# A change to a kernel

A Trainium2 kernel in raw Bass. Each change is traced through the code before it is run; then its result is given, and at the end why.

## The inputs

From the reference program:

~~~python
D_MODEL = 1024
BATCH = 1
SEQ = 256
DEPTH = 2
MEM_LEN = 256
HEAD_DIM = 64
LRU_WIDTH = 256
LRU_BLOCKS = 4
LRU_BLOCK = LRU_WIDTH // LRU_BLOCKS
CONV_WIDTH = 4
LRU_C = 8.0
FOX_HEADS = 8
FOX_WIDTH = FOX_HEADS * HEAD_DIM
RET_HEADS = 4
RET_WIDTH = RET_HEADS * HEAD_DIM
MIX_WIDTH = LRU_WIDTH + FOX_WIDTH + RET_WIDTH
SPLIT_SIZES = (LRU_WIDTH, LRU_WIDTH, FOX_WIDTH, FOX_WIDTH, FOX_WIDTH, FOX_HEADS, RET_WIDTH, RET_WIDTH, RET_WIDTH, RET_WIDTH)
IN_WIDTH = sum(SPLIT_SIZES)
CROSS_HEADS = 4
CROSS_HEAD_DIM = D_MODEL // CROSS_HEADS
D_FF = ((8 * D_MODEL + 3 * 256 - 1) // (3 * 256)) * 256
Q_BLOCK = 128
RET_CHUNK = 128
ROPE_THETA = 10000.0
EPS = 1e-6
NSA_HEADS = 8
NSA_KV_HEADS = 2
CMP_LEN = 32
CMP_STRIDE = 16
CMP_HIDDEN = 256
SLC_LEN = 64
SLC_TOPN = 16
NSA_WINDOW = 512
FORCE_SCORE = 1e4
SB_HEADS = 4
SWA_HEADS = 4
SWA_KV_HEADS = 2
SWA_WINDOW = 128
NUM_BUCKETS = 32
MAX_DISTANCE = 128
N_BIAS_HEADS = NSA_HEADS + SWA_HEADS
D_FF_2 = 2816
NORM_EPS = 1e-6
def setup_inputs(seed=0):
    out = dict(first_inputs(seed))
    for name, value in second_inputs(seed + 1).items():
        if name != "x":
            out[name + "_2"] = value
    return out
def setup_inputs(seed=0):
    import zlib
    import numpy as np
    out = dict(_drawn_inputs(seed))
    spreads = {}
    factors = {'post_mix_g': 2.709,
     'b_rg': 8.0,
     'b_ig': 8.0,
     'pre_cross_g': 3.152,
     'post_cross_g': 2.76,
     'pre_ffn_g': 2.673,
     'post_ffn_g': 3.909,
     'ffn1_norm_2': 8.0,
     'mix_norm_2': 8.0,
     'nsa_q_norm_2': 8.0,
     'nsa_k_norm_2': 8.0,
     'nsa_cmp_k_w1_2': 2.901,
     'nsa_cmp_k_w2_2': 2.865,
     'swa_q_norm_2': 8.0,
     'swa_k_norm_2': 8.0,
     'swa_sinks_2': 42.338,
     'ffn2_norm_2': 8.0}
    for name, (base, spread) in spreads.items():
        noise = np.random.default_rng([zlib.crc32(name.encode()), seed]).standard_normal(out[name].shape)
        drawn = base * np.exp(spread * noise) if base else spread * noise
        out[name] = __import__('jax').numpy.asarray(drawn.astype(out[name].dtype))
    for name, factor in factors.items():
        out[name] = (out[name] * factor).astype(out[name].dtype)
    return out
~~~

## The kernel

This version passes the check below. Parts that the changes do not touch are left out, as marked.

~~~python
import numpy as np
import concourse.bass as bass
from concourse import mybir
F32 = mybir.dt.float32
F32R = mybir.dt.float32r
BF16 = mybir.dt.bfloat16
I32 = mybir.dt.int32
ACT = mybir.ActivationFunctionType
ALU = mybir.AluOpType
AX = mybir.AxisListType
P = 128
D = 1024
KT = D // P
S = 256
ST = S // P
DEPTH = 2
HD = 64
EPS = 1e-6
# ... lines 19 to 45 left out
def columns(**widths):
    at, out = 0, {}
# ... lines 48 to 60 left out
class Signal:
    def __init__(self, nc, name, step=1):
        self.sem, self.step, self.n = nc.alloc_semaphore(name), step, 0
    def at(self, n):
        assert n > 0
        return self.sem, self.step * n
    def next(self):
        self.n += 1
        return self.sem, self.step
    def last(self):
        return self.at(self.n)
def build(nc, A):
    T, AC, V, G, SY = nc.tensor, nc.scalar, nc.vector, nc.gpsimd, nc.sync
# ... lines 74 to 100 left out
    sq = sb("sq", [P, KT, S])
# ... lines 102 to 105 left out
    root, rinv = sb("root", [P, 2, S]), sb("rinv", [P, 2, S])
    scale, scale_col = sb("scale", [P, S]), sb("scale_col", [P, 4])
# ... lines 108 to 113 left out
    avg = sb("avg", [P, P])
# ... lines 115 to 123 left out
    bank = [nc.alloc_psum_tensor(f"bank{i}", [P, 512], F32)[:, :] for i in range(8)]
    two = lambda b: b.rearrange("p (a s) -> p a s", a=2)
    dense = [two(bank[0]), two(bank[1])]
    acc = [two(bank[i]) for i in range(2, 6)]
    misc = [two(bank[6]), two(bank[7])]
    flat = lambda t: t.rearrange("p a s -> p (a s)")
    root_f, rinv_f = flat(root), flat(rinv)
    eps, one = eps_t[:, 0:1], eps_t[:, 1:2]
    scale_2 = scale.unsqueeze(1).broadcast_to([P, 2, S])
    c = lambda name: con[:, CON[name]]
    small_1 = lambda name: small[:, SM1[name]]
# ... lines 135 to 169 left out
    zt, spt = ([t[:, 384 * h:384 * (h + 1)] for h in range(4)] for t in (zts, spts))
    sig = lambda name, step=1: Signal(nc, name, step)
    loaded = [sig(f"loaded{r}", 16) for r in range(RING)]
    hi_done, lo_done, half_used = sig("hi_done"), sig("lo_done"), sig("half_used")
    got_con, got_x, got_mem, got_pos = (sig(n, 16) for n in ("got_con", "got_x", "got_mem", "got_pos"))
    got_small, got_bias, wrote_vec, got_table = (
        sig(n, 16) for n in ("got_small", "got_bias", "wrote_vec", "got_table"))
    skewed = sig("skewed", 16)
    stored = sig("stored", 16)
# ... lines 179 to 187 stand in the diff
    proj_out, rows_out, kv_out, cross_out = (sig(n) for n in ("proj_out", "rows_out", "kv_out", "cross_out"))
    f_read, f_abs, f_exp, f_min, f_ln, c_ready, c_made, c_read = (
        sig(n) for n in ("f_read", "f_abs", "f_exp", "f_min", "f_ln", "c_ready", "c_made", "c_read"))
    conv_made, lru_gated, lam_ln, lam_scaled, decay_made, root_in, gelu_made, lru_made, lru_hi = (
        sig(n) for n in ("conv_made", "lru_gated", "lam_ln", "lam_scaled", "decay_made", "root_in", "gelu_made",
                         "lru_made", "lru_hi"))
    scores_made, scores_read, max_made, exp_made, probs_made, turned, probT_made, probT_made2, values_made = (
        sig(n) for n in ("scores_made", "scores_read", "max_made", "exp_made", "probs_made", "turned",
                         "probT_made", "probT_made2", "values_made"))
    scores_low, scores_high, values_low, values_high = (
        sig(n) for n in ("scores_low", "scores_high", "values_low", "values_high"))
    y_hi_made, y_made = sig("y_hi_made"), sig("y_made")
    scores_side, values_side = (scores_low, scores_high), (values_low, values_high)
    sel_scores_made, win_scores_made, sel_read, win_read, nsa_values_low, nsa_values_high, nsa_hi, nsa_y = (
        sig(n) for n in ("sel_scores_made", "win_scores_made", "sel_read", "win_read",
                         "nsa_values_low", "nsa_values_high", "nsa_hi", "nsa_y"))
    nsa_values_side = (nsa_values_low, nsa_values_high)
    swa_scores_low, swa_scores_high, swa_values_low, swa_values_high, swa_hi, swa_y, sb_values_low, sb_values_high = (
        sig(n) for n in ("swa_scores_low", "swa_scores_high", "swa_values_low", "swa_values_high", "swa_hi", "swa_y",
# ... lines 207 to 210 left out
        sig(n) for n in ("rot_turned", "rot_made", "ret_scores", "ret_decayed", "ret_values", "ret_copied",
                         "ret_mean", "ret_centred", "ret_squared"))
    ret_var, ret_rooted, ret_gate, ret_normed, ret_hi, ret_made = (
        sig(n) for n in ("ret_var", "ret_rooted", "ret_gate", "ret_normed", "ret_hi", "ret_made"))
    wg_ready, mix_out, mix_rows, head_sq, head_mean, head_root, head_normed = (
        sig(n) for n in ("wg_ready", "mix_out", "mix_rows", "head_sq", "head_mean", "head_root", "head_normed"))
    blocks_copied, blocks_made, cmp_hi, cmp_split, cmp_hidden, cmp_turned, cmp_copied, cmp_made, cmp_out = (
        sig(n) for n in ("blocks_copied", "blocks_made", "cmp_hi", "cmp_split", "cmp_hidden", "cmp_turned", "cmp_copied", "cmp_made",
                         "cmp_out"))
    kc_mean, kc_root, kc_normed, gate_made, gate_copied, gate_turned, gate_ready, gates_out = (
        sig(n) for n in ("kc_mean", "kc_root", "kc_normed", "gate_made", "gate_copied", "gate_turned", "gate_ready",
                         "gates_out"))
    mix_read7 = sig("mix_read7")
    sb_scores, sb_abs, sb_ln, sb_strict, sb_sums, sb_less, sb_w, sb_hi, sb_y = (
        sig(n) for n in ("sb_scores", "sb_abs", "sb_ln", "sb_strict", "sb_sums", "sb_less", "sb_w",
                         "sb_hi", "sb_y"))
    branch_gate, branch_read, branch_sum, merged_hi, merged = (
        sig(n) for n in ("branch_gate", "branch_read", "branch_sum", "merged_hi", "merged"))
    def slot_end(name):
        return half_used.at(2 * SLOT_AT[name] + 2)
    def down_end(f, b):
        if b % 2 == 0:
            return down_made.at(2 * f + b // 2 + 1)
        return half_used.at(2 * SLOT_AT[(f, "down", 0)] + FT * (b + 1) // HK)
    def wo_end(block, l, b):
        return half_used.at(2 * SLOT_AT[(block, l, "wo2")] + b + 1)
    def norm_no(L, k, add=False):
        n = 1 + 6 * L + 2 * k + add if L < DEPTH else 1 + 6 * DEPTH + 3 * (L - DEPTH) + k
        return n if n > 1 else 0
    added = [norm_no(L, k, True) for L in range(DEPTH) for k in range(3)]
    by_pairs = [norm_no(L, k) for L in range(DEPTH) for k in (1, 2)] + [norm_no(DEPTH, 0)]
    def sums_before(n):
        return 3 * n - len([a for a in added if a < n]) - 3 * len([a for a in by_pairs if a < n])
    def tensor_program():
# ... lines 245 to 248 left out
        def keep_busy(n, free, out):
            if free:
                T.wait_ge(*free)
            for _ in range(n):
                T.matmul(out[:, 0, :], ones.bitcast(BF16)[:, 0:P], ones.bitcast(BF16), start=True, stop=True)
# ... lines 254 to 262 left out
        def pair_of_squares(n, b):
            T.wait_ge(*squared.at(4 * n + b + 1))
            for k in (2 * b, 2 * b + 1):
                m = T.matmul(misc[0][:, 0, :], avg, sq[:, k, :], start=k == 0, stop=k == KT - 1, skip_group_check=True)
            if b == 3:
                m.then_inc(*mean_made.next())
# ... lines 269 to 304 left out
        def out_by_halves(at, out, parts, ready, then=None):
            for i in range(4):
                if ready[i]:
                    T.wait_ge(*ready[i])
# ... lines 309 to 317 left out
        def mean_square(n, out):
            T.wait_ge(*summed.at(sums_before(n) + 3))
            for k in range(2):
                m = T.matmul(out, avg, sq[:, k, :], start=k == 0, stop=k == 1)
            return m
        def norm_scale(n, by_rows=False):
            if n == 0:
                T.wait_ge(*consts_set.at(5))
            m = mean_square(n, misc[0][:, 0, :])
            if by_rows:
                for rt in range(ST):
                    for k in range(2):
                        m = T.matmul(misc[1][:, 0, rt:rt + 1], sq[:, k, rt * P:(rt + 1) * P], avg[:, 0:1],
                                     start=k == 0, stop=k == 1)
            m.then_inc(*mean_made.next())
        def norm_add(n):
            for b, ready in ((0, summed.at(sums_before(n) + 2)), (3, squared.at(4 * n + 4))):
                T.wait_ge(*ready)
# ... lines 336 to 341 stand in the diff
        def causal_turn(dst, src):
            for to, frm in ((0, S), (1, 0), (2, P)):
                m = T.transpose(dst[:, to * P:(to + 1) * P], src[:, frm:frm + P], c("ident"))
            return m
        def first_weights(name):
            return lo_done.at(2 * SLOT_AT[name] + 1)
        def ffn(f, fed, n, then):
            slot_T((f, "gate", 0), dense[0], xn_hi, xn_lo, fed=fed, squares=n if n in by_pairs else None)
            if n not in by_pairs:
                norm_scale(n)
# ... lines 352 to 370 left out
        for L in range(DEPTH):
# ... lines 372 to 377 left out
            for n, name in enumerate(["fk0", "fk1", "rq", "rk", "rg", "lx", "ly"]):
                T.wait_ge(*proj_out.at(9 * L + n + 1))
                slot_T(at(name), dense[n % 2], xn_hi, xn_lo)
                if L == 0 and n == 0:
                    T.wait_ge(*got_bias.at(3))
                    T.matmul(bank[5][0:12, 0:VEC], tbl34, onehot, start=True, stop=True).then_inc(*vec_made.next())
                    mean_square(1, misc[0][:, 0, :]).then_inc(*mean_made.next())
# ... lines 385 to 495 left out
            def cross_values(h):
# ... lines 497 to 499 left out
                for dt in range(2):
                    for kt in range(2):
                        m = T.matmul(misc[h % 2][:, dt, :], mem_kv[4 + h][:, kt, dt * P:(dt + 1) * P],
                                     fox_probT[h][:, kt * S:(kt + 1) * S], start=kt == 0, stop=kt == 1)
                m.then_inc(*values_made.next())
            for h in range(4):
                cross_scores(h)
            cross_turn(0)
            for h in range(3):
                cross_turn(h + 1)
                cross_values(h)
            cross_values(3)
            T.wait_ge(*y_made.at(8 * L + 6))
# ... lines 513 to 523 stand in the diff
            ffn(DEPTH + 2 * l, 3 * L, norm_no(L, 0), at("nq0"))
            def project(n, form=slot_T, **how):
                if n == 8:
                    T.wait_ge(*mix_out.at(7 * l + 7))
                elif n == 9:
                    T.wait_ge(*mix_rows.at(3 * l + 1))
                else:
                    T.wait_ge(*mix_out.at(7 * l + n - 1))
                form(at(("nq0", "nq1", "nk", "nc", "sq", "sk", "wq", None, "nv", "sv")[n]), dense[n % 2], xn_hi, xn_lo, **how)
            slot_T(at("nq0"), dense[0], xn_hi, xn_lo, fed=3 * L + 1)
            norm_scale(norm_no(L, 1), True)
# ... lines 535 to 599 left out
            T.matmul(misc[0][:, 1, 0:N_CMP], c("blk"), k_root, start=True, stop=True).then_inc(*kc_mean.next())
# ... lines 601 to 650 left out
            def nsa_turn(n):
# ... lines 652 to 661 left out
                T.transpose(bank[6][0:N_CMP, P:S], sel[:, CL], c("ident")).then_inc(*turned.next())
            def nsa_values(p):
# ... lines 664 to 669 left out
                for b in range(2):
                    for kt, cols, frm in ((0, slice(0, S), slice(0, S)), (1, slice(P, S), slice(S, S + P))):
                        for n in (0, 1):
                            v = proj[:, 8, kt, b * P + n * HD:b * P + (n + 1) * HD]
                            T.matmul(bank[7][group_rows(n), cols], v, probT[n][:, b, frm], start=b == kt == 0, stop=False,
                                     skip_group_check=True)
# ... lines 676 to 778 left out
    def scalar_program():
        own = sig("act_own")
        def split_hi(name, parts=(0, 1)):
            for m in [2 * SLOT_AT[name] + part for part in parts]:
# ... lines 783 to 785 left out
                AC.activation(w_hi[m % RING], raw[m % RING], ACT.Copy).then_inc(*hi_done.next())
# ... lines 787 to 791 left out
        def square_pair(src, b):
            AC.activation(sq[:, pair_of(b), :], src, ACT.Square).then_inc(*squared.next())
        def in_pair(i, gain, b):
# ... lines 795 to 798 left out
            AC.activation(xn_hi[:, 2 * b, :], x[:, 2 * b, :], ACT.Copy, scale=gain[:, 2 * b:2 * b + 1])
            AC.activation(xn_hi[:, 2 * b + 1, :], x[:, 2 * b + 1, :], ACT.Copy, scale=gain[:, 2 * b + 1:2 * b + 2]
                          ).then_inc(*in_hi.next())
        def norm_in(i, gain, pairs=range(4)):
            if 0 in pairs:
                load_sqrt()
            for b in pairs:
                in_pair(i, gain, b)
                square_pair(x[:, pair_of(b), :], b)
        def norm_scale(n, by_rows=False):
            AC.wait_ge(*mean_made.at(n + 1))
            i = AC.activation(root[:, 0, :], misc[0][:, 0, :], ACT.Sqrt, bias=eps)
# ... lines 811 to 828 stand in the diff
        def ffn(f, i, gain, n, pairs, beside):
            def silu(j):
                AC.wait_ge(*gate_read.at(FB * f + j + 1))
                AC.activation(act_t, act_t, ACT.Silu).then_inc(*silu_made.next())
            def hidden(j):
                AC.wait_ge(*up_read.at(FB * f + j + 1))
                AC.activation(hid_hi[:, 2 * j:2 * j + 2, :], act_t, ACT.Copy).then_inc(*hid_hi_made.next())
            norm_in(i, gain, pairs)
            ahead((f, "gate", 0))
            norm_scale(n)
# ... lines 839 to 854 left out
        def memory_step(name):
# ... lines 856 to 859 left out
            elif name == "fk1":
                AC.wait_ge(*vec_made.at(1))
                AC.activation(vec_sb, bank[5][0:12, 0:VEC], ACT.Copy, scale=8.0).then_inc(*vec_copied.next())
                AC.wait_ge(*mean_made.at(2))
                AC.activation(root[:, 1, :], misc[0][:, 0, :], ACT.Sqrt, bias=eps).then_inc(*rooted.next())
            elif name in ("rq", "rk", "rg", "lx"):
                b = ("rq", "rk", "rg", "lx").index(name)
                AC.wait_ge(*mem_normed.at(b + 1))
                AC.activation(mem_hi[:, pair_of(b), :], xn[:, pair_of(b), :], ACT.Copy).then_inc(*mem_hi_done.next())
# ... lines 869 to 872 left out
        for L in range(DEPTH):
# ... lines 874 to 876 left out
            if L:
                AC.wait_ge(*small_ready.at(L))
# ... lines 879 to 884 left out
            def out_rows(n, name):
                AC.wait_ge(*slot_end(at(name)))
# ... lines 887 to 891 left out
            AC.activation(f8[:, 1, :], f8[:, 0, :], ACT.Abs, bias=small[0:8, SM1["fox_b"]]).then_inc(*f_abs.next())
            AC.activation(stat[:, 0, 0:2], small_1("lam"), ACT.Abs).then_inc(*own.next())
            AC.wait_ge(*f_abs.last())
            AC.activation(f8[:, 1, :], f8[:, 1, :], ACT.Exp, scale=-1.0).then_inc(*f_exp.next())
            AC.wait_ge(*own.last())
            AC.activation(stat[:, 0, 0:2], stat[:, 0, 0:2], ACT.Exp, scale=-1.0).then_inc(*own.next())
            AC.wait_ge(*f_exp.last())
            AC.activation(f8[:, 1, :], f8[:, 1, :], ACT.Ln, bias=one[0:8]).then_inc(*f_ln.next())
            AC.wait_ge(*own.last())
            AC.activation(stat[:, 0, 0:2], stat[:, 0, 0:2], ACT.Ln, bias=one).then_inc(*lam_ln.next())
# ... lines 902 to 907 left out
            def read_memory_slot(n):
                AC.wait_ge(*slot_end(at(f"ck{n}" if n < 4 else f"cv{n - 4}")))
                AC.activation(mem_kv[n], dense[n % 2], ACT.Copy).then_inc(*kv_out.next())
# ... lines 911 to 932 left out
            AC.activation(y_hi[:, 0:2, :], lru_h, ACT.Copy).then_inc(*lru_hi.next())
# ... lines 934 to 941 left out
            def fox_copy(h):
# ... lines 943 to 945 left out
                AC.activation(fox_probT[h % 4][:, 0:384], fox_bank(h)[:, 0:384], ACT.Copy).then_inc(*probT_made.next())
            def fox_out(p):
                for side in values_side:
                    AC.wait_ge(*side.at(4 * L + p + 1))
                AC.activation(y_hi[:, 2 + p, :], misc[p % 2][:, 0, :], ACT.Copy).then_inc(*y_hi_made.next())
# ... lines 951 to 972 left out
            AC.activation(root_f, bank[7], ACT.Sqrt, bias=eps).then_inc(*ret_rooted.next())
# ... lines 974 to 977 left out
            AC.activation(y_hi[:, 6:8, :], lru_u, ACT.Copy).then_inc(*ret_hi.next())
# ... lines 979 to 988 left out
            def cross_exps(h):
                s4 = fox_stat(h)
                AC.wait_ge(*max_made.at(head + h + 1))
                for rt in range(2):
                    i = AC.activation(fox_logit[h][:, rt * S:(rt + 1) * S], acc[h][:, rt, :], ACT.Exp,
                                      bias=s4[:, 1, rt:rt + 1], scale=0.0625, accum_out=s4[:, 2, rt:rt + 1])
                i.then_inc(*exp_made.next())
            def cross_copy(h):
                AC.wait_ge(*turned.at(head + h + 1))
                AC.activation(fox_probT[h], flat(acc[h]), ACT.Copy).then_inc(*probT_made.next())
            def cross_heads_out(h):
                AC.wait_ge(*values_made.at(4 * L + h + 1))
                AC.activation(y_hi[:, 2 * h:2 * h + 2, :], misc[h % 2], ACT.Copy).then_inc(*y_hi_made.next())
            for h in range(4):
                cross_exps(h)
            cross_copy(0)
            ahead(at("co0"))
            for h in range(3):
                cross_copy(h + 1)
                cross_heads_out(h)
# ... lines 1009 to 1020 stand in the diff
            if l == 0:
                AC.wait_ge(*got_small.at(L + 1))
            def next_in(i, gain, ready=None):
                def pair(b):
                    if b == 0 and ready:
                        AC.wait_ge(*ready)
                    norm_in(i, gain, range(b, b + 1))
                return pair
            if l == 0:
                ffn(DEPTH, 3 * L, next_2("ffn1"), norm_no(L, 0), range(4),
                    next_in(3 * L + 1, small_2("mix"), small_ready.at(L)))
            else:
                ffn(DEPTH + 2 * l, 3 * L, small_2("ffn1"), norm_no(L, 0), range(3, 4), next_in(3 * L + 1, small_2("mix")))
            norm_in(3 * L + 1, small_2("mix"), range(3, 4))
            def squares(n, tiles, ready):
                AC.wait_ge(*ready)
                if n >= 4:
                    AC.wait_ge(*head_mean.at(5 * l + n - 3))
                AC.activation(sq[:, 2 * (n % 4):2 * (n % 4) + tiles.shape[1], :], tiles, ACT.Square).then_inc(*head_sq.next())
            def head_norm(n, w):
# ... lines 1041 to 1043 left out
                AC.activation(root_f[:, 0:w * S], bank[4 + n % 2][:, 0:w * S], ACT.Sqrt, bias=eps).then_inc(*head_root.next())
# ... lines 1045 to 1056 left out
            def cmp_blocks(which):
                AC.wait_ge(*blocks_made.at(2 * l + which + 1))
                AC.activation(cmp_parts[which][0], blocks, ACT.Copy).then_inc(*cmp_hi.next())
            def cmp_hidden_of(which):
                AC.wait_ge(*slot_end(at(("k", "v")[which] + "1")))
# ... lines 1062 to 1066 left out
            def cmp_out_of(which):
                AC.wait_ge(*cmp_made.at(2 * l + which + 1))
                if which:
                    AC.activation(vc, misc[1][0:N_CMP, 0, 0:P], ACT.Copy).then_inc(*cmp_out.next())
                else:
                    AC.activation(kc, misc[0][:, 0, 0:N_CMP], ACT.Copy)
                    AC.activation(k_root, misc[0][:, 0, 0:N_CMP], ACT.Square).then_inc(*cmp_out.next())
            def out_rows(slot, name):
                AC.wait_ge(*slot_end(at(name)))
                for rt in range(ST):
                    i = AC.activation(proj[:, slot, rt, :], dense[slot % 2][:, rt, :], ACT.Copy,
                                      scale=scale_col[:, rt:rt + 1])
                i.then_inc(*mix_rows.next())
            ahead(at("nq0"))
            AC.wait_ge(*slot_end(at("nq0")))
# ... lines 1082 to 1103 left out
            for rt in range(ST):
                i = AC.activation(proj[:, 7, 1, rt * P:(rt + 1) * P], dense[1][:, 1, rt * P:(rt + 1) * P], ACT.Copy,
                                  scale=scale_col[:, rt:rt + 1])
# ... lines 1107 to 1118 left out
            AC.activation(k_root, misc[0][:, 1, 0:N_CMP], ACT.Sqrt, bias=eps).then_inc(*kc_root.next())
            AC.wait_ge(*gate_made.at(l + 1))
            AC.activation(gates_T, bank[5][0:24, 0:S], ACT.Copy).then_inc(*gate_copied.next())
# ... lines 1122 to 1124 left out
            for rt in range(2):
                i = AC.activation(gate24[:, rt, :], bank[5][:, S + rt * 24:S + (rt + 1) * 24], ACT.Sigmoid,
                                  scale=scale_col[:, rt:rt + 1])
            i.then_inc(*gate_ready.next())
            head = 12 * L
            def stick_exp(h):
# ... lines 1131 to 1133 left out
                AC.activation(spt[h], src, ACT.Abs, scale=0.125).then_inc(*sb_abs.next())
                AC.wait_ge(*sb_abs.last())
                AC.activation(spt[h], spt[h], ACT.Exp, scale=-1.0).then_inc(*own.next())
# ... lines 1137 to 1144 left out
            def nsa_copy(h):
# ... lines 1146 to 1151 left out
                AC.activation(probT[h % 2][:, 0, 0:384], bank[4][:, 0:384], ACT.Copy).then_inc(*probT_made.next())
            def nsa_out(p):
                for side in nsa_values_side:
                    AC.wait_ge(*side.at(4 * l + p + 1))
                AC.activation(y_hi[:, p, :], bank[7][:, 0:S], ACT.Copy).then_inc(*nsa_hi.next())
# ... lines 1157 to 1173 left out
            AC.activation(spts, spts, ACT.Ln, bias=one).then_inc(*sb_ln.next())
# ... lines 1175 to 1184 left out
            def swa_copy(h):
# ... lines 1186 to 1188 left out
                AC.activation(probT[0][:, h % 2, 0:384], bank[4][:, 0:384], ACT.Copy).then_inc(*probT_made.next())
            def swa_out(p):
                for side in swa_values_side:
                    AC.wait_ge(*side.at(2 * l + p + 1))
                AC.activation(y_hi[:, 6 + p, :], bank[6][:, 0:S], ACT.Copy).then_inc(*swa_hi.next())
# ... lines 1194 to 1198 left out
            def stick_out(h):
                for side in sb_values_side:
                    AC.wait_ge(*side.at(2 * l + h // 2 + 1))
                AC.activation(y_hi[:, 4 + h // 2, :], bank[7][:, 0:S], ACT.Copy).then_inc(*sb_hi.next())
# ... lines 1203 to 1222 left out
            for b in range(4):
# ... lines 1224 to 1228 left out
                AC.activation(merged_in_hi[:, 2 * b:2 * b + 2, :], sq[:, 0:2, :], ACT.Copy).then_inc(*merged_hi.next())
            beside = next_in(3 * L + 2, small_2("ffn2"))
# ... lines 1231 to 1236 left out
            beside = next_in(3 * (L + 1), small_2("ffn1"), small_ready.at(L + 1)) if l + 1 < DEPTH else lambda b: None
            ffn(DEPTH + 2 * l + 1, 3 * L + 2, small_2("ffn2"), norm_no(L, 2), range(3, 4), beside)
    def vector_program():
        own = sig("dve_own")
        roots = [0]
        def next_root():
            roots[0] += 1
            V.wait_ge(*rooted.at(roots[0]))
# ... lines 1245 to 1252 left out
        def low_half(lo, src, hi, ready, to):
            V.wait_ge(*ready)
            V.tensor_tensor(lo, src, hi.bitcast(F32), ALU.subtract).then_inc(*to.next())
        def add_squares(n, pairs):
            for b in pairs:
                V.wait_ge(*squared.at(4 * n + b + 1))
                if b > 1:
                    V.wait_ge(*summed.at(sums_before(n) + b - 1))
                V.tensor_tensor(sq[:, 0:2, :], sq[:, 0:2, :], sq[:, pair_of(b), :], ALU.add).then_inc(*summed.next())
        def in_pair(i, gain, b):
            V.wait_ge(*in_hi.at(4 * i + b + 1))
            for k in (2 * b, 2 * b + 1):
                m = V.scalar_tensor_tensor(xn_lo[:, k, :], x[:, k, :], gain[:, k:k + 1],
                                           xn_hi[:, k, :].bitcast(F32), ALU.mult, ALU.subtract)
            m.then_inc(*in_lo.next())
        def norm_in(i, gain, update, done=0, beside=None):
            if done:
                in_pair(i, gain, done - 1)
            for b in range(done, 5):
                if b < 4 and update:
                    update(b)
                if b > done:
                    in_pair(i, gain, b - 1)
                if b == 1 and beside:
                    split_lo(beside, (1,))
        def norm_scale(by_rows=False):
            next_root()
            V.reciprocal(scale, root[:, 0, :]).then_inc(*own.next())
# ... lines 1281 to 1304 stand in the diff
            return update
        def ffn(f, i, gain, update, done, beside):
            def silu(j):
                V.wait_ge(*slot_end((f, "gate", j)))
                if j:
                    V.wait_ge(*hid_made.at(FB * f + j))
                V.tensor_tensor(act_t, dense[0], scale_2, ALU.mult).then_inc(*gate_read.next())
            def hidden(j):
                V.wait_ge(*slot_end((f, "up", j)))
                V.wait_ge(*silu_made.at(FB * f + j + 1))
# ... lines 1315 to 1318 left out
            norm_in(i, gain, update, done)
# ... lines 1320 to 1332 left out
        def half_update(f):
            def update(b):
                V.wait_ge(*down_end(f, b))
                V.scalar_tensor_tensor(sq[:, pair_of(b), :], acc[b], 0.5, scale_2, ALU.mult, ALU.mult).then_inc(*own.next())
# ... lines 1337 to 1340 left out
        def new_small(L):
# ... lines 1342 to 1344 left out
            V.tensor_copy(small, small_next).then_inc(*small_ready.next())
            V.wait_ge(*small_ready.last())
# ... lines 1347 to 1351 left out
        def memory_step(b):
            if b == 0:
                next_root()
                V.reciprocal(rinv_f[:, 0:S], root[:, 1, :]).then_inc(*inverted.next())
                V.wait_ge(*got_con.at(1))
                V.wait_ge(*inverted.last())
# ... lines 1358 to 1366 left out
        update = None
        for L in range(DEPTH):
# ... lines 1369 to 1378 left out
            def out_T(n, name):
                V.wait_ge(*slot_end(at(name)))
# ... lines 1381 to 1391 left out
            V.wait_ge(*slot_end(at("f")))
            V.tensor_tensor(f8[:, 0, :], dense[1][0:8, 0, :], scale[0:8, :], ALU.mult).then_inc(*f_read.next())
            V.wait_ge(*f_read.last())
            V.wait_ge(*f_abs.at(L + 1))
            V.tensor_scalar(f8[:, 0, :], f8[:, 0, :], small[0:8, SM1["fox_b"]], 0.0, ALU.add, ALU.min).then_inc(*own.next())
# ... lines 1397 to 1400 left out
            V.tensor_tensor_scan(f8[:, 1, :], ones_row, f8[:, 0, :], 0.0, ALU.mult, ALU.add).then_inc(*own.next())
# ... lines 1402 to 1404 left out
            for h in range(8):
                V.wait_ge(*c_made.at(8 * L + h + 1))
                V.tensor_tensor(c_late[:, h, :], acc[h % 4][:, 0, :], c("causal"), ALU.add)
                V.tensor_tensor(c_early[:, h, :], acc[h % 4][:, 0, 0:P], c("causal")[:, P:S], ALU.add).then_inc(*c_read.next())
# ... lines 1409 to 1411 left out
            V.tensor_scalar(st(1), small_1("lam"), -1.0, 0.0, ALU.mult, ALU.max).then_inc(*own.next())
            V.wait_ge(*own.last())
            V.tensor_tensor(st(1), st(1), st(0), ALU.add).then_inc(*own.next())
# ... lines 1415 to 1435 left out
            V.scalar_tensor_tensor(lru_u, lru_u, 1.0, lru_t, ALU.add, ALU.mult).then_inc(*root_in.next())
# ... lines 1437 to 1449 left out
            def rotary(n):
# ... lines 1451 to 1455 left out
                V.tensor_tensor(other, acc[n], sin.unsqueeze(1).broadcast_to([P, 2, S]), ALU.mult).then_inc(*own.next())
                V.wait_ge(*own.last())
                V.tensor_tensor(dst, dst, other, ALU.add).then_inc(*rot_made.next())
            head = 12 * L
            V.wait_ge(*wrote_vec.at(1))
            def fox_max(h):
# ... lines 1462 to 1466 left out
                V.tensor_tensor_reduce(lg[:, S:S + P], src[:, S:S + P], c_early[:, h, :], 1.0, LOWEST,
                                       ALU.add, ALU.max, s4[:, 0, 1:2]).then_inc(*scores_read.next())
                V.wait_ge(*scores_read.last())
                V.tensor_scalar(s4[:, 1, :], s4[:, 0, :], -0.125, None, ALU.mult).then_inc(*max_made.next())
            def fox_weights(h):
                lg, s4 = fox_logit[h % 4], fox_stat(h)
                V.wait_ge(*exp_made.at(head + h + 1))
                V.reciprocal(s4[:, 3, :], s4[:, 2, :]).then_inc(*own.next())
# ... lines 1475 to 1508 left out
            V.tensor_tensor(lru_u, lru_u, misc[0], ALU.subtract).then_inc(*ret_centred.next())
            V.wait_ge(*ret_rooted.at(L + 1))
            V.reciprocal(rinv_f, root_f).then_inc(*own.next())
            V.wait_ge(*own.last())
            ahead(at("wo0"))
            V.tensor_tensor(lru_u, lru_u, rinv, ALU.mult).then_inc(*own.next())
# ... lines 1515 to 1521 left out
            update = norm_add(norm_no(L, 0, True), small_1("post_mix"), beside=at("cq0"))
            norm_in(3 * L + 1, small_1("pre_cross"), update, beside=at("cq0"))
            for n in range(4):
# ... lines 1525 to 1527 left out
                V.wait_ge(*slot_end(at(f"cq{n}")))
                V.tensor_tensor(proj[:, n, :, :], dense[n % 2], scale_2, ALU.mult).then_inc(*cross_out.next())
            head = 12 * L + 8
            def cross_max(h):
                s4 = fox_stat(h)
                V.wait_ge(*scores_made.at(4 * L + h + 1))
                V.tensor_reduce(s4[:, 0, :], acc[h], AX.X, ALU.max).then_inc(*scores_read.next())
                V.wait_ge(*scores_read.last())
                V.tensor_scalar(s4[:, 1, :], s4[:, 0, :], -0.0625, None, ALU.mult).then_inc(*max_made.next())
            def cross_weights(h):
                s4, lg = fox_stat(h), fox_logit[h]
                V.wait_ge(*exp_made.at(head + h + 1))
                V.reciprocal(s4[:, 3, :], s4[:, 2, :]).then_inc(*own.next())
                V.wait_ge(*own.last())
                for rt in range(2):
                    m = V.tensor_scalar(lg[:, rt * S:(rt + 1) * S], lg[:, rt * S:(rt + 1) * S], s4[:, 3, rt:rt + 1],
                                        None, ALU.mult)
                m.then_inc(*probs_made.next())
            cross_max(0)
            for h in range(3):
                cross_max(h + 1)
                cross_weights(h)
            cross_weights(3)
            ahead(at("co0"))
            for h in range(4):
                low_half(y_lo[:, 2 * h:2 * h + 2, :], misc[h % 2], y_hi[:, 2 * h:2 * h + 2, :],
# ... lines 1554 to 1571 stand in the diff
            at = lambda name: ("b2", l, name)
            def second_small(L):
                new_small(L)
                wg = small_2("w_gate").rearrange("p (k n) -> p k n", k=KT)
                V.tensor_tensor(wg, wg, small_2("mix").unsqueeze(2).broadcast_to([P, KT, 24]), ALU.mult
                                ).then_inc(*wg_ready.next())
            def next_in(i, gain, update):
                def pair(b):
                    if b:
                        in_pair(i, gain, b - 1)
                    update(b)
                return pair
            update = half_update(DEPTH + 2 * l)
            mix_in = next_in(3 * L + 1, small_2("mix"), update)
# ... lines 1586 to 1595 left out
            def out_T(n, name):
                V.wait_ge(*slot_end(at(name)))
                V.tensor_tensor(proj[:, n, :, :], dense[n % 2], scale_2, ALU.mult).then_inc(*mix_out.next())
            def head_norm(n, tiles, gain):
                w = tiles.shape[1]
                V.wait_ge(*head_root.at(5 * l + n + 1))
                V.reciprocal(rinv_f[:, 0:w * S], root_f[:, 0:w * S]).then_inc(*own.next())
                V.wait_ge(*own.last())
                V.scalar_tensor_tensor(tiles, tiles, gain, rinv[:, 0:w, :], ALU.mult, ALU.mult).then_inc(*head_normed.next())
# ... lines 1605 to 1633 left out
            V.wait_ge(*slot_end(at("wkv")))
            V.tensor_tensor(proj[:, 7, 0, :], dense[1][:, 0, :], scale, ALU.mult).then_inc(*mix_read7.next())
# ... lines 1636 to 1641 left out
            V.reciprocal(k_root, k_root).then_inc(*own.next())
# ... lines 1643 to 1645 left out
            def read_gate_slot(n):
                V.wait_ge(*slot_end(at(f"bg{n}")))
# ... lines 1648 to 1675 left out
            def nsa_weights(pos):
# ... lines 1677 to 1679 left out
                V.reciprocal(s6[:, 3, :], s6[:, 2, :]).then_inc(*own.next())
# ... lines 1681 to 1717 left out
            def swa_max(h):
# ... lines 1719 to 1725 left out
                V.tensor_tensor_reduce(lg[:, EARLY_Q], bank[2 + h % 2][:, EARLY_Q], table[:, 8 + of, P:S], 1.0, LOWEST,
                                       ALU.add, ALU.max, s4[:, 0, 1:2]).then_inc(*scores_read.next())
# ... lines 1728 to 1732 left out
            def swa_weights(h):
# ... lines 1734 to 1736 left out
                V.tensor_tensor(s4[:, 3, :], s4[:, 2, :], e2, ALU.add).then_inc(*own.next())
                V.wait_ge(*own.last())
                V.reciprocal(s4[:, 3, :], s4[:, 3, :]).then_inc(*own.next())
                V.wait_ge(*own.last())
                normed_probs(lg, s4)
            def stick_strict(h):
                V.wait_ge(*sb_ln.at(l + 1))
                V.scalar_tensor_tensor(spt[h], zt[h], 0.0, spt[h], ALU.max, ALU.add).then_inc(*own.next())
# ... lines 1745 to 1779 left out
            for b in range(4):
                V.wait_ge(*slot_end(at(f"up{b}")))
# ... lines 1782 to 1790 left out
                V.tensor_tensor(t3[0], t3[0], t3[1], ALU.add).then_inc(*own.next())
                V.wait_ge(*own.last())
                V.tensor_tensor(t3[0], t3[0], t3[2], ALU.add).then_inc(*branch_sum.next())
# ... lines 1794 to 1798 left out
            def add(b):
                V.wait_ge(*wo_end("b2", l, b))
                V.tensor_tensor(x[:, pair_of(b), :], x[:, pair_of(b), :], wo_out[b], ALU.add).then_inc(*x_updated.next())
            beside = next_in(3 * L + 2, small_2("ffn2"), add)
# ... lines 1803 to 1818 left out
    def pool_program():
        own = sig("pool_own")
        def fetch_small(n):
            G.dma_start(small_next if n else small, A["small"][n]).then_inc(*got_small.next())
        def add_squares(n):
            for b in range(1, 4):
                G.wait_ge(*squared.at(4 * n + b + 1))
                if b > 1:
                    G.wait_ge(*summed.at(sums_before(n) + b - 1))
                G.tensor_tensor(sq[:, 0:2, :], sq[:, 0:2, :], sq[:, pair_of(b), :], ALU.add).then_inc(*summed.next())
# ... lines 1829 to 1864 left out
        for L in range(DEPTH):
            for k in range(3):
                if L and k == 0:
                    add_squares(norm_no(L, k))
                if k == 1:
                    G.wait_ge(*slot_end(("b1", L, "co3")))
                    fetch_small(L + 1)
            if L == 0:
                skew = A["skew"].rearrange("(p h v) -> h p v", h=12, v=VEC)
                G.wait_ge(*wrote_vec.at(1))
                for h in range(12):
                    G.wait_ge(*slot_end((L, "up" if h < FB else "down", h % FB)))
                    G.dma_start(skew[h], A["vec"][h:h + 1, :].broadcast_to([P, VEC])).then_inc(*skewed.next())
        G.wait_ge(*skewed.at(12))
        G.wait_ge(*slot_end((DEPTH - 1, "down", FB - 1)))
# ... lines 1880 to 1883 left out
        for L in range(DEPTH, 2 * DEPTH):
            for k in range(3):
                if norm_no(L, k) not in by_pairs:
                    add_squares(norm_no(L, k))
                if k == 1 and L + 1 < 2 * DEPTH:
                    G.wait_ge(*slot_end(("b2", L - DEPTH, "wo3")))
# ... lines 1890 to 1940 left out
def lay_out(a):
# ... lines 1942 to 1948 left out
    at = [0]
# ... lines 1950 to 2002 left out
        (nq, nkc, nvc, nks, nvs, nkw, nvw, ngate, sq, sk, sv, wq, wk, wv, bgate) = np.split(w, np.cumsum(
            [512, 128, 128, 128, 128, 128, 128, 24, 256, 256, 256, 256, 128, 128, 3072])[:-1], axis=1)
# ... lines 2005 to 2039 left out
    bias = np.zeros((34, 12), np.float32)
    bias[0:32] = a["rel_bias_2"]
    bias[32] = BIG / 8
# ... lines 2043 to 2066 left out
~~~

## The check

Each version is built for the chip and then run in the instruction-level simulator with its race detector on. The run must end, and the outputs must be finite and agree with the reference within bounds. A version can fail by a data race, a semaphore race, a deadlock, NaN or inf, wrong values, a read of memory that it has not written, or a refusal by the build. The simulator fills memory that was never written with NaN and refuses most reads of bytes that still belong to an earlier tile.

## Change 1, to the kernel above

~~~diff
--- before.py
+++ after.py
@@ -179,9 +179,9 @@
     consts_set, vec_made, vec_copied, angle_made, trig_made, mem_hi_done, mem_normed, mem_split = (
         sig(n) for n in ("consts_set", "vec_made", "vec_copied", "angle_made", "trig_made", "mem_hi_done",
                          "mem_normed", "mem_split"))
-    small_ready = sig("small_ready")
-    squared, summed, mean_made, eps_added, rooted, inverted = (
-        sig(n) for n in ("squared", "summed", "mean_made", "eps_added", "rooted", "inverted"))
+    small_ready, spread, gained, spread_copied = (sig(n) for n in ("small_ready", "spread", "gained", "spread_copied"))
+    squared, summed, mean_made, eps_made, rooted, inverted = (
+        sig(n) for n in ("squared", "summed", "mean_made", "eps_made", "rooted", "inverted"))
     x_updated, in_hi, in_lo = sig("x_updated"), sig("in_hi"), sig("in_lo")
     gate_read, silu_made, up_read, hid_hi_made, hid_made, down_made = (
         sig(n) for n in ("gate_read", "silu_made", "up_read", "hid_hi_made", "hid_made", "down_made"))
@@ -336,6 +336,29 @@
                 for k in range(2):
                     m = T.matmul(misc[0][:, 0, :], avg, sq[:, 2 * b + k, :], start=b == k == 0, stop=b + k == 4)
             m.then_inc(*mean_made.next())
+        def column_mean(out, tile, first):
+            for rt in range(ST):
+                m = T.matmul(out[:, rt:rt + 1], tile[:, rt * P:(rt + 1) * P], avg[:, 0:1], start=first and rt == 0, stop=True,
+                             skip_group_check=True)
+            return m
+        def norm_add_columns(n, spread_no, eps_tile=None):
+            means = misc[1][:, 0, 0:ST]
+            if eps_tile:
+                T.wait_ge(*eps_made.at(eps_tile))
+                column_mean(means, root[:, 1, :], True)
+            T.wait_ge(*summed.at(sums_before(n) + 2))
+            for k in range(2):
+                column_mean(means, sq[:, k, :], not eps_tile and k == 0)
+            T.wait_ge(*squared.at(4 * n + 4))
+            for k in range(2):
+                m = column_mean(means, sq[:, 6 + k, :], False)
+            m.then_inc(*mean_made.next())
+            keep_busy(5, None, dense[0])
+            T.wait_ge(*inverted.at(spread_no))
+            for rt in range(ST):
+                m = T.matmul(misc[1][:, 1, rt * P:(rt + 1) * P], scale_col[:, rt:rt + 1].broadcast_to([P, P]), c("ident"),
+                             start=rt == 0, stop=True, skip_group_check=True)
+            m.then_inc(*spread.next())
         def causal_values(out, v_of, pT, first=True, last=True):
             T.matmul(out, v_of(0), pT[:, 0:S], start=first, stop=False, skip_group_check=True)
             return T.matmul(out[:, P:S], v_of(1), pT[:, S:S + P], start=False, stop=last, skip_group_check=True)
@@ -513,11 +536,11 @@
             for b in range(4):
                 slot_T(at(f"co{b}"), acc[b], y_hi, y_lo, second=None if b else y_made.at(8 * L + 8),
                        ahead=first_weights((L, "gate", 0)) if b == 3 else None)
-            norm_add(norm_no(L, 1, True))
-            keep_busy(50, None, dense[0])
+            norm_add_columns(norm_no(L, 1, True), 3 * L + 3)
+            keep_busy(34, None, dense[0])
             ffn(L, 3 * L + 2, norm_no(L, 2), ("b1", L + 1, "fq0") if L + 1 < DEPTH else (DEPTH, "gate", 0))
-            norm_add(norm_no(L, 2, True))
-            keep_busy(54, None, dense[0])
+            norm_add_columns(norm_no(L, 2, True), 3 * L + 4, L + 1)
+            keep_busy(34, None, dense[0])
         for L in range(DEPTH, 2 * DEPTH):
             l = L - DEPTH
             at = lambda name: ("b2", l, name)
@@ -811,18 +834,22 @@
             if by_rows:
                 i = AC.activation(scale_col[:, 2:4], misc[1][:, 0, 0:2], ACT.Sqrt, bias=eps)
             i.then_inc(*rooted.next())
-        def norm_add(n, ready, scaled=0, beside=None):
+        def norm_add(n, ready, gain=None, floor=eps, beside=None):
             load_sqrt()
             for b in sorted(ready):
                 AC.wait_ge(*ready[b])
                 square_pair(acc[b], b)
             if beside:
                 split_hi(beside, (0,))
-            if scaled:
-                AC.wait_ge(*eps_added.at(scaled))
-                AC.activation(root_f[:, 0:S], root[:, 1, :], ACT.Sqrt, bias=0.0).then_inc(*rooted.next())
+            AC.wait_ge(*mean_made.at(n + 1))
+            if gain is not None:
+                AC.activation(scale_col[:, 2:4], misc[1][:, 0, 0:2], ACT.Sqrt, bias=floor).then_inc(*rooted.next())
+                for k in range(2):
+                    m = AC.activation(sq[:, k, :], acc[0][:, k, :], ACT.Copy, scale=gain[:, k:k + 1])
+                m.then_inc(*gained.next())
+                AC.wait_ge(*spread.at(gained.n))
+                AC.activation(rinv[:, 0, :], misc[1][:, 1, :], ACT.Copy).then_inc(*spread_copied.next())
             else:
-                AC.wait_ge(*mean_made.at(n + 1))
                 AC.activation(root_f[:, 0:S], misc[0][:, 0, :], ACT.Sqrt, bias=eps).then_inc(*rooted.next())
             if beside:
                 split_hi(beside, (1,))
@@ -1009,12 +1036,12 @@
             cross_heads_out(3)
             for b in range(1, 4):
                 ahead(at(f"co{b}"))
-            norm_add(norm_no(L, 1, True), {b: slot_end(at(f"co{b}")) for b in range(4)})
+            norm_add(norm_no(L, 1, True), {b: slot_end(at(f"co{b}")) for b in range(4)}, small_1("post_cross"))
             def squares_of(b):
                 AC.wait_ge(*down_end(L, b))
                 square_pair(acc[b], b)
             ffn(L, 3 * L + 2, small_1("pre_ffn"), norm_no(L, 2), range(4), squares_of)
-            norm_add(norm_no(L, 2, True), {3: down_end(L, 3)}, L + 1)
+            norm_add(norm_no(L, 2, True), {3: down_end(L, 3)}, small_1("post_ffn"), 0.0)
         for L in range(DEPTH, 2 * DEPTH):
             l = L - DEPTH
             at = lambda name: ("b2", l, name)
@@ -1281,24 +1308,31 @@
             if by_rows:
                 V.reciprocal(scale_col[:, 0:2], scale_col[:, 2:4]).then_inc(*own.next())
             V.wait_ge(*own.last())
-        def norm_add(n, gain, scaled=None, beside=None):
-            if not scaled:
+        def norm_add(n, gain, sums=True, columns=0, beside=None):
+            if sums:
                 add_squares(n, range(1, 3))
             if beside:
                 split_lo(beside, (0,))
-            if scaled:
-                V.wait_ge(*scaled)
-                V.wait_ge(*mean_made.at(n + 1))
-                V.tensor_tensor(root[:, 1, :], misc[0][:, 0, :], root[:, 1, :], ALU.add).then_inc(*eps_added.next())
             next_root()
-            V.reciprocal(rinv_f[:, 0:S], root_f[:, 0:S]).then_inc(*inverted.next())
+            if columns:
+                V.reciprocal(scale_col[:, 0:2], scale_col[:, 2:4]).then_inc(*inverted.next())
+            else:
+                V.reciprocal(rinv_f[:, 0:S], root_f[:, 0:S]).then_inc(*inverted.next())
             def update(b):
-                if b == 0:
-                    V.wait_ge(*inverted.last())
-                for k in (2 * b, 2 * b + 1):
-                    m = V.scalar_tensor_tensor(sq[:, k, :], acc[b][:, k % 2, :], gain[:, k:k + 1],
-                                               rinv[:, 0, :], ALU.mult, ALU.mult)
-                m.then_inc(*own.next())
+                if b == 0 and columns:
+                    V.wait_ge(*gained.at(columns))
+                    V.wait_ge(*spread.at(columns))
+                    V.tensor_tensor(sq[:, 0:2, :], sq[:, 0:2, :], misc[1][:, 1, :].unsqueeze(1).broadcast_to([P, 2, S]),
+                                    ALU.mult).then_inc(*own.next())
+                else:
+                    if b == 0:
+                        V.wait_ge(*inverted.last())
+                    if b == 1 and columns:
+                        V.wait_ge(*spread_copied.at(columns))
+                    for k in (2 * b, 2 * b + 1):
+                        m = V.scalar_tensor_tensor(sq[:, k, :], acc[b][:, k % 2, :], gain[:, k:k + 1],
+                                                   rinv[:, 0, :], ALU.mult, ALU.mult)
+                    m.then_inc(*own.next())
                 V.wait_ge(*own.last())
                 V.tensor_tensor(x[:, pair_of(b), :], x[:, pair_of(b), :], sq[:, pair_of(b), :], ALU.add
                                 ).then_inc(*x_updated.next())
@@ -1554,18 +1588,16 @@
                          y_hi_made.at(8 * L + 4 + h + 1), y_made)
             for b in range(1, 4):
                 ahead(at(f"co{b}"))
-            update = norm_add(norm_no(L, 1, True), small_1("post_cross"))
+            update = norm_add(norm_no(L, 1, True), small_1("post_cross"), columns=2 * L + 1)
             n = norm_no(L, 2, True)
-            grown = []
             def squares_of(b):
                 if b == 0:
-                    V.scalar_tensor_tensor(root[:, 1, :], root[:, 0, :], EPS, root[:, 0, :], ALU.mult, ALU.mult
-                                           ).then_inc(*own.next())
-                    grown.append(own.last())
+                    V.scalar_tensor_tensor(root[:, 1, :], root[:, 0, :], EPS * KT, root[:, 0, :], ALU.mult, ALU.mult
+                                           ).then_inc(*eps_made.next())
                 else:
                     add_squares(n, range(b, b + 1))
             ffn(L, 3 * L + 2, small_1("pre_ffn"), update, 0, squares_of)
-            update = norm_add(n, small_1("post_ffn"), grown[0])
+            update = norm_add(n, small_1("post_ffn"), False, 2 * L + 2)
         last = update
         for L in range(DEPTH, 2 * DEPTH):
             l = L - DEPTH
~~~

### Trace

1. Hunks, in order.
- Signals: `spread`, `gained`, `spread_copied` are added; `eps_added` becomes `eps_made`.
- Tensor: `column_mean` and `norm_add_columns` are added. They use `misc[1]` (bank 7): columns 0–1 for means, 256–511 for the spread. They read `root[:, 1, :]`, `sq`, `scale_col`.
- Tensor calls: spread numbers are 3L+3 and 3L+4, and `keep_busy` counts shrink.
- Scalar `norm_add`: roots go to `scale_col[:, 2:4]`, `acc[0]` is gained into `sq[:, 0:2]`, and bank 7 is copied to `rinv[:, 0, :]`.
- Scalar calls pass a gain, and the post-ffn one a floor.
- Vector `norm_add`: column reciprocal, and `update(0)` reads bank 7.
- Vector calls: columns 2L+1 and 2L+2; the epsilon tile is scaled by `EPS * KT`.

2. Column means: does the second column accumulate stale data? For the post-cross norm, rt=0, k=0 has `start=True`, which clears bank 7's bits over all four quadrants. rt=1 has `start=False`, finds its bit clear and overwrites. The later tiles k=1, 6 and 7 find the bits set and add. Post-ffn begins with `column_mean(means, root[:, 1, :], True)`, and everything after adds. That matches the clearing rule for a shared bank in the Trainium skill's "PSUM — Partial Sum Buffer".

3. Is the epsilon the same? Previously EPS·root² was added directly. Now each partition holds EPS·8·root², and a column sum over 128 partitions is weighted by `avg`. The fill of `avg` is left out, but as a mean over D=1024 it holds 1/1024. 128·8/1024 = 1, so the same epsilon arrives, and the floor 0.0 replaces `eps` correctly.

4. Spread shapes. The stationary operand is `scale_col[:, rt:rt + 1].broadcast_to([P, P])` and the moving operand is the identity. Output [m, n] is the sum over k of scale_col[k]·ident[k, n] = scale_col[n], so row n's factor lies in column n on every partition. Its `start=True` clears bits, not the means. ACT has read the means before `rooted`, then V gives `inverted`, which the tensor queue awaits. The order holds.

5. Semaphore numbers. `inverted` grows once in `memory_step(0)`, then once per `norm_add`. For L=0 the three norms give 2, 3, 4; for L=1, 5, 6, 7. The waits are 3L+3 = 3, 6 and 3L+4 = 4, 7, which agree if the unprinted memory lines add none. `gained.n` runs 1 to 4 in the scalar program; V's `columns` are 1, 2, 3, 4, and `spread` also counts four. `mean_made` rises once per norm, as before.

6. Can the engines wait in a ring? T gives `mean_made`; ACT gives `rooted`; V gives `inverted`; T gives `spread`; ACT and V go on. ACT issues `gained` before its `spread` wait, so no edge points back.

7. Is `sq[:, 0:2]` overwritten early? ACT's gain copies follow `AC.wait_ge(*mean_made.at(n + 1))`, attached to the last column matmul, and matmuls complete in order. V then waits for `gained`, multiplies in place, waits on `own.last()` and adds to `x`. Removing V's read of `acc[0]` is covered because V's `x_updated` now follows `gained`.

8. `root[:, 1, :]`: T reads it after `eps_made.at(L + 1)`, and a later ACT root write follows the `mean_made` that ends this reading. V reads `root[:, 0, :]` before raising `eps_made`, which T consumed before that same `mean_made`, so the removed `eps_added` wait loses nothing.

9. Reuse of bank 7. Before the first post-cross means, T has met `y_made.at(8 * L + 8)`, which follows both ACT's and V's reads of the last cross head. Before the post-ffn means, T waits for `eps_made`, raised by V after `update(0)` and after `update(1)` waited on `spread_copied`. Both spread readers are finished there.

10. `rinv` and `scale_col`. `update(1)` has `V.wait_ge(*spread_copied.at(columns))` before reading `rinv`. The last `scale_col` readers for rows belong to the earlier projections, and the next by-rows norm rewrites the columns before they serve again.

11. Who uses bank 7 while the spread is consumed? ACT: `AC.wait_ge(*spread.at(gained.n))`, then `AC.activation(rinv[:, 0, :], misc[1][:, 1, :], ACT.Copy)`. V: `V.wait_ge(*gained.at(columns))`, `V.wait_ge(*spread.at(columns))`, then a `tensor_tensor` whose second input is `misc[1][:, 1, :]`. Does anything order the two reads? `gained` comes before ACT's copy, not after it. `spread_copied` is first awaited in `update(1)`, after V's read. ACT awaits nothing that V raises after its multiply. So both engines leave on the same increment, over 128 partitions and 256 columns of one bank.

12. Is read against read harmless? "PSUM — Partial Sum Buffer" counts it as a collision: ScalarE and VectorE reads of one bank and quadrant raise the hardware error and mostly return wrong data. All four quadrants are shared here. With L=0 post-cross, `spread` reaching 1 releases both engines if ACT has already issued its gain copies; if ACT is late, V may still be reading when ACT begins. All four new norms repeat this.

13. Operands. V's multiply has one PSUM input and one SBUF input, and its output is in SBUF. The gain scales are [P, 1] per-partition operands. Each new mean or spread matmul stays in bank 7, and the spread runs after the means. `keep_busy(5, None, dense[0])` writes bank 0, as the earlier call at this point did.

14. Arithmetic, counts and reuse close. What remains is step 11: two unordered reads of bank 7, both released by `spread`, certain in structure on every pass through these norms. It is expected to be met first at L=0 post-cross as a PSUM bank conflict. The doubt is whether the detector counts two reads as a conflict; if it does not, nothing else found would stop the version. The forecast is a bank conflict, held with moderate confidence.

Verdict before the run: it fails with a data race (chance of passing: 42 in 100).

### Result

The version failed with a data race.

~~~text
PsumBankConflict: PSUM bank conflict (core 0): Activation READ(bank7) and the earlier DVE READ(bank7) both use PSUM bank 7, partitions 0-31, and nothing orders them: the earlier instruction is DVE instruction #284 and engine Activation is only synchronized with DVE instructions through #283.
Prior Instruction I-23508 : DVE TensorTensor wait:S[spread]>=1 out=[dt.float32@sq_set:[[2048, 128], [1, 512]]] in=[dt.float32@sq_set:[[2048, 128], [1, 512]], dt.float32@bank7_set+256:[[512, 128], [0, 2], [1, 256]]] op=AluOpType.mult  update:S[dve_own]++1
Current Instruction I-19995 : ACT Activation wait:S[spread]>=1 out=[dt.float32@rinv_set:[[512, 128], [1, 256]]] in=[dt.float32@bank7_set+256:[[512, 128], [1, 256]], 0, 1, 0] func=ActivationFunctionType.Copy  update:S[spread_copied]++1
~~~

## Trying a fix

Steps 11 and 12 found this fault. The DVE TensorTensor #284 is the multiply in `update(0)`, the Activation instruction the copy into `rinv[:, 0, :]`. Both carry `spread>=1` and read bank7+256. Ordering reaches only #283, before the multiply. The repair needs one reader, an order, or the two reads in different banks (or quadrants).

~~~diff
--- before.py
+++ after.py
@@ -1322,12 +1322,10 @@
                 if b == 0 and columns:
                     V.wait_ge(*gained.at(columns))
-                    V.wait_ge(*spread.at(columns))
-                    V.tensor_tensor(sq[:, 0:2, :], sq[:, 0:2, :], misc[1][:, 1, :].unsqueeze(1).broadcast_to([P, 2, S]),
+                    V.wait_ge(*spread_copied.at(columns))
+                    V.tensor_tensor(sq[:, 0:2, :], sq[:, 0:2, :], rinv[:, 0, :].unsqueeze(1).broadcast_to([P, 2, S]),
                                     ALU.mult).then_inc(*own.next())
                 else:
                     if b == 0:
                         V.wait_ge(*inverted.last())
-                    if b == 1 and columns:
-                        V.wait_ge(*spread_copied.at(columns))
                     for k in (2 * b, 2 * b + 1):
                         m = V.scalar_tensor_tensor(sq[:, k, :], acc[b][:, k % 2, :], gain[:, k:k + 1],
~~~

Only the Activation copy now reads the spread in bank 7, and `update(0)` reads the SBUF copy after `spread_copied`, so the pair is gone for all four norms. The counts stay 1 to 4. The Activation engine needs nothing from the multiply, so no ring forms. Later updates inherit the wait in program order. The remaining risk is a second fault hidden behind the first, in the column sums or in left-out lines. Chance of passing: 85 in 100.

The patched version passed the check.

The pass confirms that the unordered pair in bank 7 was the fault; the patched version was not run on a chip. The patch cures it: `update(0)` reads `rinv[:, 0, :]` after `spread_copied`, so a single engine reads the spread from PSUM. It gives up the vector engine's direct PSUM read and the overlap of its multiply with the copy. The shared `norm_add` serves all four norms, and the printed lines show no other place to mend.

## Why change 1 failed

Two reads of one PSUM bank and quadrant by two engines conflict unless something orders them. The rule comes from the message and from the Trainium skill's "PSUM — Partial Sum Buffer".

Before the change the vector engine made `rinv` in SBUF itself, and its epsilon read of `misc[0]` was ordered before the root by `eps_added`.

A chip would be harmed where the reads overlap: that page measured ScalarE-read with VectorE-read as raising the hardware error, with readers mostly getting wrong data. This kernel on a chip: not run.

The trace in hindsight. The forecast of the trace was right. Steps 11 and 12 decided it and hold. Step 14's doubt, "whether the detector counts two reads as a conflict", is settled: it does. Step 3 rested on the fill of `avg`, which is left out, and step 5 on unprinted memory lines adding no `inverted`; the patched version keeps both and passed, which supports them. The trace named no second fault, and the run showed none.

To carry over. When a change lets ScalarE and VectorE both read PSUM, whether the same columns or different columns of one bank, check that a semaphore orders the two reads or that they lie in different banks (or quadrants); a shared wait on the producer orders neither against the other, and two reads count as a conflict.
